# A change to a kernel

A Trainium2 kernel in Tile. Each change is traced through the code before it is run; then its result is given, and at the end why.

## The inputs

From the reference program:

~~~python
D_MODEL = 1024
BATCH = 1
SEQ = 512
DEPTH = 1
N_MEM = 256
D_MIX = D_MODEL
D_SGU = D_MIX // 2
D_ATT = D_MIX - D_SGU
SGU_GROUPS = 8
SGU_GROUP_DIM = D_SGU // SGU_GROUPS
CHUNK = 128
N_HEADS = 8
HEAD_DIM = D_ATT // N_HEADS
DILATED_CONFIGS = ((128, 1), (512, 4), (2048, 16))
ROPE_THETA = 500000.0
ROPE_DIM = HEAD_DIM // 4
X_HEADS = 4
X_HEAD_DIM = D_MODEL // X_HEADS
D_FF = 2816
D_IN = 2 * D_SGU + 3 * D_ATT
NORM_EPS = 1e-6
LN_EPS = 1e-5
MAX_POS_OFFSET = 4096
kernel_name = "hybrid_sgu_dilated_attn_macaron_layer"
F32 = jnp.float32
_drawn_inputs = setup_inputs
def setup_inputs(seed: int = 0) -> dict:
    key = jax.random.key(seed)
    ks = jax.random.split(key, 32)
    def w(k, shape, fan_in):
        return jax.random.normal(k, shape, F32) * (fan_in ** -0.5)
    def gain(k, shape):
        return 1.0 + 0.02 * jax.random.normal(k, shape, F32)
    L = DEPTH
    x = jax.random.normal(ks[0], (BATCH, SEQ, D_MODEL), F32)
    mem = jax.random.normal(ks[1], (BATCH, N_MEM, D_MODEL), F32)
    start = jax.random.randint(ks[2], (BATCH, 1), 0, MAX_POS_OFFSET, dtype=jnp.int32)
    positions = (start + jnp.arange(SEQ, dtype=jnp.int32)[None, :]).astype(jnp.int32)
    return {
        "x": x,
        "mem": mem,
        "positions": positions,
        "ffn1_norm": gain(ks[3], (L, D_MODEL)),
        "ffn1_w_gate": w(ks[4], (L, D_MODEL, D_FF), D_MODEL),
        "ffn1_w_up": w(ks[5], (L, D_MODEL, D_FF), D_MODEL),
        "ffn1_w_down": w(ks[6], (L, D_FF, D_MODEL), D_FF),
        "mix_norm": gain(ks[7], (L, D_MODEL)),
        "w_in": w(ks[8], (L, D_MODEL, D_IN), D_MODEL),
        "sgu_ln_g": gain(ks[9], (L, D_SGU)),
        "sgu_ln_b": 0.02 * jax.random.normal(ks[10], (L, D_SGU), F32),
        "sgu_w_s": w(ks[11], (L, SGU_GROUPS, CHUNK, CHUNK), CHUNK),
        "sgu_b_s": 1.0 + 0.1 * jax.random.normal(ks[12], (L, SGU_GROUPS, CHUNK), F32),
        "out_norm_a": gain(ks[13], (L, D_SGU)),
        "out_norm_b": gain(ks[14], (L, D_ATT)),
        "w_out": w(ks[15], (L, D_MIX, D_MODEL), D_MIX),
        "cross_norm": gain(ks[16], (L, D_MODEL)),
        "mem_norm": gain(ks[17], (L, D_MODEL)),
        "cross_wq": w(ks[18], (L, D_MODEL, D_MODEL), D_MODEL),
        "cross_wk": w(ks[19], (L, D_MODEL, D_MODEL), D_MODEL),
        "cross_wv": w(ks[20], (L, D_MODEL, D_MODEL), D_MODEL),
        "cross_wo": w(ks[21], (L, D_MODEL, D_MODEL), D_MODEL),
        "ffn2_norm": gain(ks[22], (L, D_MODEL)),
        "ffn2_w_gate": w(ks[23], (L, D_MODEL, D_FF), D_MODEL),
        "ffn2_w_up": w(ks[24], (L, D_MODEL, D_FF), D_MODEL),
        "ffn2_w_down": w(ks[25], (L, D_FF, D_MODEL), D_FF),
        "final_norm": gain(ks[26], (D_MODEL,)),
    }
def setup_inputs(seed=0):
    import zlib
    import numpy as np
    out = dict(_drawn_inputs(seed))
    spreads = {}
    factors = {'ffn1_norm': 5.747,
     'mix_norm': 2.769,
     'sgu_ln_g': 8.0,
     'sgu_ln_b': 8.0,
     'out_norm_a': 5.725,
     'out_norm_b': 6.082,
     'cross_norm': 8.0,
     'mem_norm': 8.0,
     'ffn2_norm': 8.0,
     'final_norm': 2.802}
    for name, (base, spread) in spreads.items():
        noise = np.random.default_rng([zlib.crc32(name.encode()), seed]).standard_normal(out[name].shape)
        drawn = base * np.exp(spread * noise) if base else spread * noise
        out[name] = __import__('jax').numpy.asarray(drawn.astype(out[name].dtype))
    for name, factor in factors.items():
        out[name] = (out[name] * factor).astype(out[name].dtype)
    return out
~~~

## The kernel

This version passes the check below. Parts that the changes do not touch are left out, as marked.

~~~python
import numpy as np
import concourse.bacc as _bacc
import concourse.bass as bass
import concourse.tile as tile
from concourse import mybir
from concourse.bass_utils import run_bass_kernel_spmd
F32 = mybir.dt.float32
F32R = mybir.dt.float32r
I32 = mybir.dt.int32
AF = mybir.ActivationFunctionType
ALU = mybir.AluOpType
AX = mybir.AxisListType
P = 128
S = 512
D = 1024
KD = D // P
FF = 2816
NF = FF // P
NCHUNK = 2
CF = NF // NCHUNK
NM = 256
NT = S // P
ATT_SCALE = 0.125
# ... lines 24 to 29 stand in the diff
C_ID, C_MASK, C_TRI, C_FREQ = 0, 128, 640, 768
NCONST = 776
def body(tc, I, out):
    nc = tc.nc
    from contextlib import ExitStack
    ctx = ExitStack()
    with ctx:
        base = ctx.enter_context(tc.tile_pool(name="base", bufs=1))
        hp = ctx.enter_context(tc.tile_pool(name="hp", bufs=40))
        wp = ctx.enter_context(tc.tile_pool(name="wp", bufs=3))
        sm = ctx.enter_context(tc.tile_pool(name="sm", bufs=4))
        pacc = ctx.enter_context(tc.tile_pool(name="pacc", bufs=4, space=bass.MemoryType.PSUM))
        paux = ctx.enter_context(tc.tile_pool(name="paux", bufs=4, space=bass.MemoryType.PSUM))
        gains = base.tile([P, NG], F32, name="gains")
        const = base.tile([P, NCONST], F32, name="const")
        ones = base.tile([P, P], F32, name="ones")
        X = [base.tile([P, S], F32, name=f"x{d}") for d in range(KD)]
        nc.sync.dma_start(gains, I["gains"])
        nc.vector.memset(ones, 1.0)
        ident = const[:, C_ID:C_ID + P]
        def gcol(off, k):
            return gains[:, off + k:off + k + 1]
        def acc_tile():
            return pacc.tile([P, S], F32, name="acc", tag="acc")
        def aux_tile():
            return paux.tile([P, S], F32, name="aux", tag="aux")
        def h_tile(n):
            return hp.tile([P, S], F32R, name=n, tag="h")
        def f32(ap):
            return ap.bitcast(F32)
        def load_weight(src, shape):
            raw = wp.tile([P] + shape, F32, name="wraw", tag="wraw")
            nc.sync.dma_start(raw, src)
            hi = wp.tile([P] + shape, F32R, name="whi", tag="whi")
            nc.scalar.activation(hi, raw, AF.Copy)
            lo = wp.tile([P] + shape, F32R, name="wlo", tag="wlo")
            nc.vector.tensor_sub(lo, raw, f32(hi))
            return hi, lo
        def mm3(ps, a, b, ia, ib, start, stop):
            aH, aL = a[0][ia], a[1][ia]
            bH, bL = b[0][ib], b[1][ib]
            nc.tensor.matmul(ps, lhsT=aH, rhs=bH, start=start, stop=False)
            nc.tensor.matmul(ps, lhsT=aH, rhs=bL, start=False, stop=False)
            nc.tensor.matmul(ps, lhsT=aL, rhs=bH, start=False, stop=stop)
        def rsqrt_cols(ms, n, mul, eps, name):
            v = sm.tile([P, n], F32, name=name + "v", tag="nv")
            nc.vector.tensor_scalar(v, ms, mul, eps, op0=ALU.mult, op1=ALU.add)
            yi = sm.tile([P, n], I32, name=name + "y", tag=name, bufs=2)
            nc.vector.tensor_scalar(yi, v.bitcast(I32), -0.5, 1597463007.0,
                                    op0=ALU.mult, op1=ALU.add)
            y = yi.bitcast(F32)
            t = sm.tile([P, n], F32, name=name + "t", tag="nt")
            for _ in range(3):
                nc.vector.tensor_mul(t, y, y)
                nc.vector.scalar_tensor_tensor(t, t, -0.5, v, op0=ALU.mult, op1=ALU.mult)
                nc.vector.scalar_tensor_tensor(y, t, 1.5, y, op0=ALU.add, op1=ALU.mult)
            return y
# ... lines 87 to 95 stand in the diff
                    nc.scalar.activation(sq, src, AF.Square)
                    nc.gpsimd.tensor_add(self.acc, self.acc, sq)
                self.cnt += 1
            def column(self, dim, name="rcol"):
                nt = self.n // P
                ps = aux_tile()
                for t in range(nt):
                    nc.tensor.matmul(ps[:, t:t + 1], lhsT=self.acc[:, t * P:(t + 1) * P],
                                     rhs=ones[:, 0:1], start=True, stop=True)
                return rsqrt_cols(ps[:, :nt], nt, 1.0 / dim, NORM_EPS, name)
            def rows(self, col, tag="R"):
                nt = self.n // P
                dg = self.pool.tile([P, self.n], F32, name="dg", tag="sq", bufs=2)
                for t in range(nt):
                    nc.vector.tensor_scalar_mul(dg[:, t * P:(t + 1) * P], ident, col[:, t:t + 1])
                ps = aux_tile()
                nc.tensor.matmul(ps[:, :self.n], lhsT=ones, rhs=dg, start=True, stop=True)
                R = self.pool.tile([P, self.n], F32, name="R", tag=tag, bufs=1)
                nc.scalar.activation(R, ps[:, :self.n], AF.Copy)
                return R
        class Norm:
            def __init__(self, off):
# ... lines 118 to 139 stand in the diff
                        f = c * CF + j
                        ps = []
                        for src in (gate, up):
                            w = load_weight(src[f], [KD, P])
                            acc = acc_tile()
# ... lines 145 to 150 stand in the diff
                        nc.scalar.activation(s, gp, AF.Silu)
                        u = fp.tile([P, S], F32, name="u", tag="u")
                        nc.vector.tensor_mul(u, ps[1], R)
                        nc.vector.tensor_mul(u, s, u)
                        hH = fp.tile([P, S], F32R, name="hidH", tag="hidH", bufs=13)
                        hL = fp.tile([P, S], F32R, name="hidL", tag="hidL", bufs=13)
                        split_evac(hH, hL, u)
                        hid[0].append(hH)
                        hid[1].append(hL)
                    for d in range(KD):
                        acc = acc_tile()
                        for j0, j1 in ((0, 6), (6, CF)):
                            w = load_weight(down[c, d, :, j0:j1, :], [j1 - j0, P])
                            for j in range(j0, j1):
                                mm3(acc, w, hid, (slice(None), j - j0), j, j == 0, j == CF - 1)
                        nc.vector.scalar_tensor_tensor(X[d], acc, 0.5, X[d],
                                                       op0=ALU.mult, op1=ALU.add)
                        if c == NCHUNK - 1:
                            nxt.add(d)
        def rotary_tables(pool):
            pi = pool.tile([P, NT], I32, name="pos_i")
            nc.sync.dma_start(pi, I["pos"])
            pf = pool.tile([P, NT], F32, name="pos_f")
            nc.vector.tensor_copy(pf, pi)
            freq = const[:, C_FREQ:C_FREQ + 8]
# ... lines 176 to 188 left out
            for c in (c1, c2, c3):
                nc.vector.scalar_tensor_tensor(ang, kk, -c, ang, op0=ALU.mult, op1=ALU.add)
            lim = float(np.nextafter(np.float32(np.pi), np.float32(0)))
            nc.vector.tensor_scalar(ang, ang, lim, -lim, op0=ALU.min, op1=ALU.max)
            cs = pool.tile([P, 2, NT, 16], F32, name="cs")
            half = pool.tile(shp, F32, name="half")
            nc.scalar.activation(half, ang, AF.Sin, scale=0.5)
            nc.vector.tensor_mul(half, half, half)
            for r in range(2):
                nc.vector.tensor_scalar(cs[:, 0, :, r * 8:r * 8 + 8], half, -2.0, 1.0,
                                        op0=ALU.mult, op1=ALU.add)
                nc.scalar.activation(cs[:, 1, :, r * 8:r * 8 + 8], ang, AF.Sin)
            return cs
        def z_block(norm, blk, evac):
            h = (norm.H, norm.L)
            acc = [acc_tile() for _ in range(NT)]
            for kk in range(4):
                w = load_weight(I["w_in"][blk, kk], [2, S])
                for t in range(NT):
                    for k2 in range(2):
                        k = 2 * kk + k2
                        ts = slice(t * P, (t + 1) * P)
                        mm3(acc[t], h_sl(h, k, ts), w, slice(None), (slice(None), k2),
                            k == 0, k == KD - 1)
            for t in range(NT):
# ... lines 214 to 225 stand in the diff
                nc.sync.dma_start(wsr, I["w_s"])
                tri = const[:, C_TRI:C_TRI + P]
                nc.gpsimd.tensor_mul(wsr, wsr, tri[:, None, :].to_broadcast([P, 8, P]))
                ws = (mp.tile([P, 8, P], F32R, name="wsH", tag="t4", bufs=4),
                      mp.tile([P, 8, P], F32R, name="wsL", tag="t4", bufs=4))
                split_evac(ws[0], ws[1], wsr)
                U = mp.tile([P, NT, S], F32, name="U", tag="t8", bufs=4)
                V = mp.tile([P, NT, S], F32, name="V", tag="t8", bufs=4)
                def gelu_to(dst):
                    def evac(t, acc):
                        nc.scalar.activation(dst[:, t], acc, AF.Gelu, scale=col[:, t:t + 1])
                    return evac
                z_block(norm, 0, gelu_to(U))
                z_block(norm, 1, gelu_to(V))
                qk = {}
                ident_b = ident
                def qk_evac(t, acc):
                    x = mp.tile([P, S], F32, name="qk", tag="qk", bufs=4)
                    nc.scalar.activation(x, acc, AF.Copy, scale=col[:, t:t + 1])
                    xv = x.rearrange("p (h e) -> p h e", h=8)
                    c16 = cs[:, 0, t, None, :].to_broadcast([P, 8, 16])
                    s16 = cs[:, 1, t, None, :].to_broadcast([P, 8, 16])
                    a = mp.tile([P, 8, 16], F32, name="ra", tag="ra", bufs=2)
                    b = mp.tile([P, 8, 16], F32, name="rb", tag="rb", bufs=2)
# ... lines 250 to 254 left out
                qT, kT = {}, {}
                def qk_transpose(b):
                    for m in range(4):
                        ps = aux_tile()
                        for t in range(NT):
                            nc.tensor.transpose(ps[:, t * P:(t + 1) * P],
                                                qk[t][:, m * P:(m + 1) * P], ident_b)
                        hi, lo = h_tile("qkH"), h_tile("qkL")
                        split_evac(hi, lo, ps)
                        (qT if m < 2 else kT)[2 * b + m % 2] = (hi, lo)
                vH = [h_tile("vH") for _ in range(NT)]
                vL = [h_tile("vL") for _ in range(NT)]
                def v_evac(t, acc):
                    r = col[:, t:t + 1]
                    nc.scalar.activation(vH[t], acc, AF.Copy, scale=r)
# ... lines 270 to 277 stand in the diff
                      mp.tile([P, NT, S], F32R, name="vnL", tag="t8", bufs=4))
                for t in range(NT):
                    vt = V[:, t].rearrange("p (g c) -> p g c", g=8)
# ... lines 281 to 287 stand in the diff
                rs = rsqrt_cols(var.rearrange("p t g -> p (t g)"), NT * 8, 1.0 / 64, LN_EPS, "lnr")
                for t in range(NT):
                    vt = V[:, t].rearrange("p (g c) -> p g c", g=8)
                    r = rs[:, t * 8:(t + 1) * 8]
                    nc.vector.tensor_mul(vt, vt, r[:, :, None].to_broadcast(hshape))
                    nc.gpsimd.tensor_mul(V[:, t], V[:, t], lng)
                    nc.gpsimd.tensor_add(V[:, t], V[:, t], lnb)
                    split_evac(vn[0][:, t], vn[1][:, t], V[:, t])
                for g in range(0, 8, 2):
                    ps = aux_tile().rearrange("p (a t c) -> p a t c", a=2, t=NT)
                    for a in range(2):
                        cs_ = slice((g + a) * 64, (g + a + 1) * 64)
                        mm3(ps[:, a], ws, (vn[0][:, :, cs_], vn[1][:, :, cs_]),
                            (slice(None), g + a), slice(None), True, True)
                        nc.vector.scalar_tensor_tensor(U[:, :, cs_], ps[:, a],
                                                       gcol(G_BS, g + a), U[:, :, cs_],
# ... lines 304 to 438 stand in the diff
                nrs = sm.tile([P, NT], F32, name="nrs16", tag="nrs16", bufs=1)
# ... lines 440 to 507 stand in the diff
        for d in range(KD):
            nc.vector.scalar_tensor_tensor(X[d], X[d], gcol(G_FIN, d), R,
                                           op0=ALU.mult, op1=ALU.mult)
            nc.sync.dma_start(out[d], X[d])
def _constants():
    c = np.zeros((P, NCONST), np.float32)
    c[:, C_ID:C_ID + P] = np.eye(P, dtype=np.float32)
    dist = 384 + np.arange(P)[:, None] - np.arange(S)[None, :]
    m = ((dist >= 0) & (dist <= 128)).astype(np.int64)
    m += (dist >= 0) & (dist % 4 == 0)
    m += (dist >= 0) & (dist % 16 == 0)
    c[:, C_MASK:C_MASK + S] = np.where(m > 0, np.log(np.maximum(m, 1)) / ATT_SCALE, -1e30)
    c[:, C_TRI:C_TRI + P] = np.triu(np.ones((P, P), np.float32))
    c[:, C_FREQ:C_FREQ + 8] = np.power(500000.0, -2.0 * np.arange(8) / 16)
# ... lines 522 to 524 left out
def _by_out_tile(w):
    K, N = w.shape
    return np.ascontiguousarray(w.reshape(K // P, P, N // P, P).transpose(2, 1, 0, 3))
def _by_out_block(w):
    K, N = w.shape
    return np.ascontiguousarray(w.reshape(4, 2, P, N // S, S).transpose(3, 0, 2, 1, 4))
def _down(w):
    return np.ascontiguousarray(w.reshape(NCHUNK, CF, P, KD, P).transpose(0, 3, 2, 1, 4))
def pack(x, mem, positions, ffn1_norm, ffn1_w_gate, ffn1_w_up, ffn1_w_down,
         mix_norm, w_in, sgu_ln_g, sgu_ln_b, sgu_w_s, sgu_b_s,
         out_norm_a, out_norm_b, w_out, cross_norm, mem_norm,
# ... lines 536 to 556 left out
        "w_out": _by_out_tile(np.asarray(w_out[0])),
        "wq": _by_out_tile(np.asarray(cross_wq[0])),
        "wk": _by_out_tile(np.asarray(cross_wk[0])),
        "wv": _by_out_block(np.asarray(cross_wv[0])),
        "wo": _by_out_tile(np.asarray(cross_wo[0])),
# ... lines 562 to 578 left out
~~~

## The check

Each version is built for the chip and then run in the instruction-level simulator with its race detector on. The run must end, and the outputs must be finite and agree with the reference within bounds. A version can fail by a data race, a semaphore race, a deadlock, NaN or inf, wrong values, a read of memory that it has not written, or a refusal by the build. The simulator fills memory that was never written with NaN and refuses most reads of bytes that still belong to an earlier tile. Tile gives a tile its slot at its first write; tiles of one tag take their slots in the order in which the code first writes them, while other ready work may be reordered; a deadlock over slots is found when the kernel is built. The race detector takes semaphore waits and drains, with what follows from them, as order. Queue order serves between TensorE's matmuls and transposes, except in the row-tile case below; on another engine it does not order a compute instruction's write after an earlier compute instruction's read, whatever the distance. It also counts as data races, when nothing orders them, two engines on one PSUM bank and 32-partition quadrant, reads included; two matmuls from different row tiles of one tiling mode into one bank and quadrant; and two Pool instructions in which different Q7 cores both read or both write the same 16 partitions, the cores being counted from each operand's start partition. A wait on an engine's compute instruction covers its earlier compute instructions. Most reads of SBUF or PSUM bytes last written under another tensor's name are refused, padding included.

## Change 1, to the kernel above

~~~diff
--- before.py
+++ after.py
@@ -24,6 +24,8 @@
 X_SCALE = 0.0625
 LN_EPS = 1e-5
 NORM_EPS = 1e-6
+LAG = 3
+SB = 6
 G_FFN1, G_MIX, G_CROSS, G_MEM, G_FFN2, G_FIN, G_OA, G_OB, G_BS = (
     0, 8, 16, 24, 32, 40, 48, 52, 56)
 NG = 64
@@ -87,9 +89,9 @@
         class Stats:
             def __init__(self, pool, n=S):
                 self.pool, self.n, self.cnt = pool, n, 0
-                self.acc = pool.tile([P, n], F32, name="sqacc", tag="sqacc", bufs=1)
             def add(self, src):
                 if self.cnt == 0:
+                    self.acc = self.pool.tile([P, self.n], F32, name="sqacc", tag="sqacc", bufs=1)
                     nc.scalar.activation(self.acc, src, AF.Square)
                 else:
                     sq = self.pool.tile([P, self.n], F32, name="sq", tag="sq", bufs=2)
@@ -118,22 +120,25 @@
                 self.off = off
                 self.H, self.L = [None] * KD, [None] * KD
                 self.stats = Stats(base)
+            def split(self, d):
+                g = gcol(self.off, d)
+                self.H[d], self.L[d] = h_tile("hH"), h_tile("hL")
+                nc.scalar.activation(self.H[d], X[d], AF.Copy, scale=g)
+                nc.vector.scalar_tensor_tensor(self.L[d], X[d], g, f32(self.H[d]),
+                                               op0=ALU.mult, op1=ALU.subtract)
+            def square(self, d):
+                self.stats.add(X[d])
             def add(self, d):
                 if self.off is not None:
-                    g = gcol(self.off, d)
-                    self.H[d], self.L[d] = h_tile("hH"), h_tile("hL")
-                    nc.scalar.activation(self.H[d], X[d], AF.Copy, scale=g)
-                    nc.vector.scalar_tensor_tensor(self.L[d], X[d], g, f32(self.H[d]),
-                                                   op0=ALU.mult, op1=ALU.subtract)
-                self.stats.add(X[d])
+                    self.split(d)
+                self.square(d)
         def split_evac(hi, lo, src):
             nc.scalar.activation(hi, src, AF.Copy)
             nc.vector.tensor_sub(lo, src, f32(hi))
         def ffn(norm, gate, up, down, nxt):
             h = (norm.H, norm.L)
             with tc.tile_pool(name="ffn", bufs=2) as fp:
-                col = norm.stats.column(D)
-                R = norm.stats.rows(col)
+                R = None
                 for c in range(NCHUNK):
                     hid = ([], [])
                     for j in range(CF):
@@ -145,6 +150,11 @@
                             for k in range(KD):
                                 mm3(acc, w, h, (slice(None), k), k, k == 0, k == KD - 1)
                             ps.append(acc)
+                        if R is None:
+                            if not norm.stats.cnt:
+                                for d in range(KD):
+                                    norm.square(d)
+                            R = norm.stats.rows(norm.stats.column(D))
                         gp = fp.tile([P, S], F32, name="gp", tag="gp")
                         nc.vector.tensor_mul(gp, ps[0], R)
                         s = fp.tile([P, S], F32, name="s", tag="s")
@@ -214,12 +224,12 @@
                 evac(t, acc[t])
         def h_sl(h, k, ts):
             return h[0][k][:, ts], h[1][k][:, ts]
-        def mixers(norm, cs, nxt):
+        def mixers(norm, cs):
             col = norm.stats.column(D)
             hshape = [P, 8, 64]
             with tc.tile_pool(name="mix", bufs=1) as mp:
-                lng = mp.tile([P, S], F32, name="lng", tag="s2", bufs=4)
-                lnb = mp.tile([P, S], F32, name="lnb", tag="s2", bufs=4)
+                lng = mp.tile([P, S], F32, name="lng", tag="s2", bufs=SB)
+                lnb = mp.tile([P, S], F32, name="lnb", tag="s2", bufs=SB)
                 nc.sync.dma_start(lng, I["ln"][0:1, :].to_broadcast([P, S]))
                 nc.sync.dma_start(lnb, I["ln"][1:2, :].to_broadcast([P, S]))
                 wsr = wp.tile([P, 8, P], F32, name="wsr", tag="wraw")
@@ -270,8 +280,9 @@
                     nc.vector.scalar_tensor_tensor(vL[t], acc, r, f32(vH[t]),
                                                    op0=ALU.mult, op1=ALU.subtract)
                 z_block(norm, 2, qk_evac)
+                z_block(norm, 3, v_evac)
                 qk_transpose(0)
-                z_block(norm, 3, v_evac)
+                z_block(norm, 4, qk_evac)
                 mu = mp.tile([P, NT, 8], F32, name="mu")
                 var = mp.tile([P, NT, 8], F32, name="var")
                 vn = (mp.tile([P, NT, S], F32R, name="vnH", tag="t8", bufs=4),
@@ -281,7 +292,7 @@
                     nc.vector.tensor_reduce(mu[:, t], vt, axis=AX.X, op=ALU.add)
                     nc.vector.tensor_scalar(mu[:, t], mu[:, t], 1.0 / 64, None, op0=ALU.mult)
                     nc.vector.tensor_sub(vt, vt, mu[:, t, :, None].to_broadcast(hshape))
-                    sq = mp.tile([P, S], F32, name="vsq", tag="s2", bufs=4)
+                    sq = mp.tile([P, S], F32, name="vsq", tag="s2", bufs=SB)
                     nc.scalar.activation(sq, V[:, t], AF.Square)
                     nc.vector.tensor_reduce(var[:, t], sq.rearrange("p (g c) -> p g c", g=8),
                                             axis=AX.X, op=ALU.add)
@@ -304,135 +315,157 @@
                                                        op0=ALU.add, op1=ALU.mult)
                 ssa = mp.tile([P, NT], F32, name="ssa")
                 for t in range(NT):
-                    sq = mp.tile([P, S], F32, name="usq", tag="s2", bufs=4)
+                    sq = mp.tile([P, S], F32, name="usq", tag="s2", bufs=SB)
                     nc.scalar.activation(sq, U[:, t], AF.Square, accum_out=ssa[:, t:t + 1])
                 ra = rsqrt_cols(ssa, NT, 1.0 / S, NORM_EPS, "ra4")
                 for t in range(NT):
                     nc.gpsimd.tensor_scalar(U[:, t], U[:, t], ra[:, t:t + 1], None, op0=ALU.mult)
-                stats = Stats(mp)
+                stats = Stats(base)
                 YB = mp.tile([P, NT, S], F32, name="YB", tag="t8", bufs=4)
-                def attend(hp_):
-                    yb = YB[:, hp_]
-                    (qH, qL), (kH, kL) = qT[hp_], kT[hp_]
-                    for r in range(2):
-                        rows = slice(r * 64, (r + 1) * 64)
-                        for i in range(NT):
-                            n = (i + 1) * P
-                            N = max(n, 256)
-                            sc = aux_tile()
-                            qs = (rows, slice(i * P, (i + 1) * P))
-                            mm3(sc[:, :N], (qH, qL), (kH, kL), qs, (rows, slice(0, N)),
-                                True, True)
-                            s = mp.tile([P, S], F32, name="s", tag="s2", bufs=4)
-                            nmx = sm.tile([P, 1], F32, name="nmx", tag="nmx")
-                            nc.vector.tensor_tensor_reduce(
-                                out=s[:, :n], in0=sc[:, :n],
-                                in1=const[:, C_MASK + S - n:C_MASK + S],
-                                scale=-ATT_SCALE, scalar=3e38, op0=ALU.add, op1=ALU.min,
-                                accum_out=nmx)
-                            Z = sm.tile([P, 1], F32, name="Z", tag="Z")
-                            nc.scalar.activation(s[:, :n], s[:, :n], AF.Exp, bias=nmx,
-                                                 scale=-1.0, accum_out=Z)
-                            rz = sm.tile([P, 1], F32, name="rz", tag="rz")
-                            nc.vector.reciprocal(rz, Z)
-                            nc.gpsimd.tensor_scalar(s[:, :n], s[:, :n], rz, None, op0=ALU.mult)
-                            tr = aux_tile()
-                            for kt in range(i + 1):
-                                nc.tensor.transpose(tr[:, kt * P:(kt + 1) * P],
-                                                    s[:, kt * P:(kt + 1) * P], ident)
-                            if i % 2 == 0:
-                                nk = i + 2
-                                pt = tuple(mp.tile([P, 4, 256], F32R, name="pt", tag="t4", bufs=4)
-                                           for _ in range(2))
-                                for p in pt:
-                                    nc.gpsimd.memset(f32(p[:, nk - 1, 0:P]), 0.0)
-                            c0 = (i % 2) * P
-                            trv = tr.rearrange("p (k c) -> p k c", k=4)[:, :i + 1]
-                            split_evac(pt[0][:, :i + 1, c0:c0 + P], pt[1][:, :i + 1, c0:c0 + P],
-                                       trv)
-                            if i % 2 == 1:
-                                pv = aux_tile()
-                                for kt in range(nk):
-                                    mm3(pv[:, :256], (vH[kt], vL[kt]), pt,
-                                        (slice(None), slice(hp_ * P, (hp_ + 1) * P)),
-                                        (slice(None), kt), kt == 0, kt == nk - 1)
-                                nc.scalar.activation(yb[rows, (i - 1) * P:(i + 1) * P],
-                                                     pv[rows, :256], AF.Copy)
-                    stats.add(yb)
-                attend(0)
-                attend(1)
-                z_block(norm, 4, qk_evac)
-                qk_transpose(1)
+                units = [(m, r, i) for m in range(4) for r in range(2) for i in range(NT)]
+                prob, pts = {}, {}
+                def scores(u):
+                    m, r, i = units[u]
+                    rows = slice(r * 64, (r + 1) * 64)
+                    n = (i + 1) * P
+                    N = max(n, 256)
+                    sc = aux_tile()
+                    mm3(sc[:, :N], qT[m], kT[m], (rows, slice(i * P, (i + 1) * P)),
+                        (rows, slice(0, N)), True, True)
+                    s = mp.tile([P, S], F32, name="s", tag="s2", bufs=SB)
+                    nmx = sm.tile([P, 1], F32, name="nmx", tag="nmx")
+                    nc.vector.tensor_tensor_reduce(
+                        out=s[:, :n], in0=sc[:, :n], in1=const[:, C_MASK + S - n:C_MASK + S],
+                        scale=-ATT_SCALE, scalar=3e38, op0=ALU.add, op1=ALU.min, accum_out=nmx)
+                    Z = sm.tile([P, 1], F32, name="Z", tag="Z")
+                    nc.scalar.activation(s[:, :n], s[:, :n], AF.Exp, bias=nmx, scale=-1.0,
+                                         accum_out=Z)
+                    rz = sm.tile([P, 1], F32, name="rz", tag="rz")
+                    nc.vector.reciprocal(rz, Z)
+                    nc.gpsimd.tensor_scalar(s[:, :n], s[:, :n], rz, None, op0=ALU.mult)
+                    prob[u] = s
+                def transposes(u):
+                    m, r, i = units[u]
+                    s = prob.pop(u)
+                    tr = aux_tile()
+                    for kt in range(i + 1):
+                        nc.tensor.transpose(tr[:, kt * P:(kt + 1) * P],
+                                            s[:, kt * P:(kt + 1) * P], ident)
+                    if i % 2 == 0:
+                        pts[m, r, i // 2] = tuple(
+                            mp.tile([P, 4, 256], F32R, name="pt", tag="t4", bufs=4)
+                            for _ in range(2))
+                        for p in pts[m, r, i // 2]:
+                            nc.gpsimd.memset(f32(p[:, i + 1, 0:P]), 0.0)
+                    pt = pts[m, r, i // 2]
+                    c0 = (i % 2) * P
+                    split_evac(pt[0][:, :i + 1, c0:c0 + P], pt[1][:, :i + 1, c0:c0 + P],
+                               tr.rearrange("p (k c) -> p k c", k=4)[:, :i + 1])
+                def values(u):
+                    m, r, i = units[u]
+                    if i % 2 == 0:
+                        return
+                    rows = slice(r * 64, (r + 1) * 64)
+                    pv = aux_tile()
+                    pt = pts.pop((m, r, i // 2))
+                    for kt in range(i + 1):
+                        mm3(pv[:, :256], (vH[kt], vL[kt]), pt,
+                            (slice(None), slice(m * P, (m + 1) * P)),
+                            (slice(None), kt), kt == 0, kt == i)
+                    nc.scalar.activation(YB[rows, m, (i - 1) * P:(i + 1) * P],
+                                         pv[rows, :256], AF.Copy)
+                    if r == 1 and i == NT - 1:
+                        stats.add(YB[:, m])
                 yH, yL = [None] * KD, [None] * KD
-                for b in range(4):
-                    ps = aux_tile()
-                    for t in range(NT):
-                        nc.tensor.transpose(ps[:, t * P:(t + 1) * P],
-                                            U[:, t, b * P:(b + 1) * P], ident)
-                    yH[b], yL[b] = h_tile("yH"), h_tile("yL")
-                    g = gcol(G_OA, b)
-                    nc.scalar.activation(yH[b], ps, AF.Copy, scale=g)
-                    nc.vector.scalar_tensor_tensor(yL[b], ps, g, f32(yH[b]),
-                                                   op0=ALU.mult, op1=ALU.subtract)
-                attend(2)
-                attend(3)
-                colb = stats.column(S, "rcolb")
-                Rb = stats.rows(colb, "Rb")
+                nu = len(units)
+                for u in range(nu + LAG + 1):
+                    if u == nu // 2 - LAG - 1:
+                        qk_transpose(1)
+                    if u < nu:
+                        scores(u)
+                    if 0 <= u - LAG < nu:
+                        transposes(u - LAG)
+                    if 0 <= u - LAG - 1 < nu:
+                        values(u - LAG - 1)
+                    if u == nu // 2:
+                        for b in range(4):
+                            ps = aux_tile()
+                            for t in range(NT):
+                                nc.tensor.transpose(ps[:, t * P:(t + 1) * P],
+                                                    U[:, t, b * P:(b + 1) * P], ident)
+                            yH[b], yL[b] = h_tile("yH"), h_tile("yL")
+                            g = gcol(G_OA, b)
+                            nc.scalar.activation(yH[b], ps, AF.Copy, scale=g)
+                            nc.vector.scalar_tensor_tensor(yL[b], ps, g, f32(yH[b]),
+                                                           op0=ALU.mult, op1=ALU.subtract)
+                Rb = stats.rows(stats.column(S, "rcolb"))
                 for b in range(4):
                     nc.vector.scalar_tensor_tensor(YB[:, b], YB[:, b], gcol(G_OB, b), Rb,
                                                    op0=ALU.mult, op1=ALU.mult)
                     yH[4 + b], yL[4 + b] = h_tile("yH"), h_tile("yL")
                     split_evac(yH[4 + b], yL[4 + b], YB[:, b])
-                for d0 in range(0, KD, 4):
-                    acc = [acc_tile() for _ in range(4)]
-                    w = [None] * 4
-                    for part in range(2):
-                        for j in range(4):
-                            if part == 0:
-                                w[j] = load_weight(I["w_out"][d0 + j], [KD, P])
-                            for k in range(4 * part, 4 * part + 4):
-                                mm3(acc[j], w[j], (yH, yL), (slice(None), k), k,
-                                    k == 0, k == KD - 1)
+            return yH, yL
+        def mix_out(y, nxt):
+            for d0 in range(0, KD, 4):
+                acc = [acc_tile() for _ in range(4)]
+                w = [None] * 4
+                for part in range(2):
                     for j in range(4):
-                        nc.vector.tensor_add(X[d0 + j], acc[j], X[d0 + j])
-                        nxt.add(d0 + j)
-        def cross(norm, nxt):
+                        if part == 0:
+                            w[j] = load_weight(I["w_out"][d0 + j], [KD, P])
+                        for k in range(4 * part, 4 * part + 4):
+                            mm3(acc[j], w[j], y, (slice(None), k), k, k == 0, k == KD - 1)
+                for j in range(4):
+                    nc.vector.tensor_add(X[d0 + j], acc[j], X[d0 + j])
+                    nxt.add(d0 + j)
+        def mem_rows():
+            stats = Stats(base, NM)
+            for k in range(0, KD, 4):
+                raw = wp.tile([P, 4, NM], F32, name="mraw0", tag="wraw")
+                nc.sync.dma_start(raw, I["memT"][k:k + 4].rearrange("k p n -> p k n"))
+                for j in range(4):
+                    stats.add(raw[:, j])
+            return stats.rows(stats.column(D, "rcolm"), "mR")
+        def mem_split(mR):
+            mH, mL = [], []
+            for k in range(0, KD, 2):
+                raw = wp.tile([P, 2, NM], F32, name="mraw", tag="wraw")
+                nc.sync.dma_start(raw, I["memT"][k:k + 2].rearrange("k p n -> p k n"))
+                for j in range(2):
+                    nc.vector.scalar_tensor_tensor(raw[:, j], raw[:, j], gcol(G_MEM, k + j), mR,
+                                                   op0=ALU.mult, op1=ALU.mult)
+                hi = h_tile("mH").rearrange("p (k n) -> p k n", k=2)
+                lo = h_tile("mL").rearrange("p (k n) -> p k n", k=2)
+                split_evac(hi, lo, raw)
+                mH += [hi[:, 0], hi[:, 1]]
+                mL += [lo[:, 0], lo[:, 1]]
+            return mH, mL
+        def cross(norm, y, mR, nxt):
             with tc.tile_pool(name="cross", bufs=1) as cp:
-                mr = [cp.tile([P, 4, NM], F32, name="mraw", tag="xpt", bufs=4) for _ in range(2)]
-                mraw = [mr[k // 4][:, k % 4] for k in range(KD)]
-                mstats = Stats(cp, NM)
-                for k in range(KD):
-                    nc.sync.dma_start(mraw[k], I["memT"][k])
-                    mstats.add(mraw[k])
-                mR = mstats.rows(mstats.column(D, "rcolm"))
-                mH = [cp.tile([P, NM], F32R, name=f"mH{k}") for k in range(KD)]
-                mL = [cp.tile([P, NM], F32R, name=f"mL{k}") for k in range(KD)]
-                for k in range(KD):
-                    nc.vector.scalar_tensor_tensor(mraw[k], mraw[k], gcol(G_MEM, k), mR,
-                                                   op0=ALU.mult, op1=ALU.mult)
-                    split_evac(mH[k], mL[k], mraw[k])
+                m = mem_split(mR)
+                mix_out(y, norm)
                 kH = [cp.tile([P, NM], F32R, name=f"kH{k}") for k in range(KD)]
                 kL = [cp.tile([P, NM], F32R, name=f"kL{k}") for k in range(KD)]
                 for d in range(KD):
                     w = load_weight(I["wk"][d], [KD, P])
                     acc = acc_tile()
                     for k in range(KD):
-                        mm3(acc[:, :NM], w, (mH, mL), (slice(None), k), k, k == 0, k == KD - 1)
+                        mm3(acc[:, :NM], w, m, (slice(None), k), k, k == 0, k == KD - 1)
                     split_evac(kH[d], kL[d], acc[:, :NM])
-                vH = [cp.tile([P, D], F32R, name=f"xvH{m}") for m in range(2)]
-                vL = [cp.tile([P, D], F32R, name=f"xvL{m}") for m in range(2)]
+                vH = [cp.tile([P, D], F32R, name=f"xvH{t}") for t in range(2)]
+                vL = [cp.tile([P, D], F32R, name=f"xvL{t}") for t in range(2)]
                 for blk in range(2):
                     acc = [acc_tile() for _ in range(2)]
                     for kk in range(4):
                         w = load_weight(I["wv"][blk, kk], [2, S])
-                        for m in range(2):
+                        for t in range(2):
                             for k2 in range(2):
                                 k = 2 * kk + k2
-                                mm3(acc[m], h_sl((mH, mL), k, slice(m * P, (m + 1) * P)), w,
+                                mm3(acc[t], h_sl(m, k, slice(t * P, (t + 1) * P)), w,
                                     slice(None), (slice(None), k2), k == 0, k == KD - 1)
-                    for m in range(2):
+                    for t in range(2):
                         bs = slice(blk * S, (blk + 1) * S)
-                        split_evac(vH[m][:, bs], vL[m][:, bs], acc[m])
+                        split_evac(vH[t][:, bs], vL[t][:, bs], acc[t])
                 col = norm.stats.column(D)
                 rs = sm.tile([P, NT], F32, name="rs16", tag="rs16", bufs=1)
                 nc.vector.tensor_scalar(rs, col, X_SCALE, None, op0=ALU.mult)
@@ -440,68 +473,93 @@
                 nc.vector.tensor_scalar(nrs, col, -X_SCALE, None, op0=ALU.mult)
                 qH, qL = [None] * KD, [None] * KD
                 oH, oL = [None] * KD, [None] * KD
+                prob = {}
+                def queries(d):
+                    w = load_weight(I["wq"][d], [KD, P])
+                    acc = acc_tile()
+                    for k in range(KD):
+                        mm3(acc, w, (norm.H, norm.L), (slice(None), k), k, k == 0, k == KD - 1)
+                    qH[d], qL[d] = h_tile("qH"), h_tile("qL")
+                    split_evac(qH[d], qL[d], acc)
+                def scores(h, i0):
+                    sc = aux_tile().rearrange("p (a n) -> p a n", a=2)
+                    for a in range(2):
+                        for e in range(2):
+                            d = 2 * h + e
+                            mm3(sc[:, a], h_sl((qH, qL), d, slice((i0 + a) * P, (i0 + a + 1) * P)),
+                                (kH, kL), slice(None), d, e == 0, e == 1)
+                    mx = sm.tile([P, 2], F32, name="mx", tag="nmx")
+                    nc.vector.tensor_reduce(mx, sc, axis=AX.X, op=ALU.max)
+                    nc.vector.tensor_mul(mx, mx, nrs[:, i0:i0 + 2])
+                    p = cp.tile([P, 2, NM], F32, name="xp", tag="xp", bufs=4)
+                    Z = sm.tile([P, 2], F32, name="xZ", tag="Z")
+                    for a in range(2):
+                        nc.scalar.activation(p[:, a], sc[:, a], AF.Exp, bias=mx[:, a:a + 1],
+                                             scale=rs[:, i0 + a:i0 + a + 1],
+                                             accum_out=Z[:, a:a + 1])
+                    rz = sm.tile([P, 2], F32, name="xrz", tag="rz")
+                    nc.vector.reciprocal(rz, Z)
+                    for a in range(2):
+                        nc.gpsimd.tensor_scalar(p[:, a], p[:, a], rz[:, a:a + 1], None,
+                                                op0=ALU.mult)
+                    prob[h, i0] = p
+                def transposes(h, i0, pt):
+                    p = prob.pop((h, i0))
+                    tr = aux_tile().rearrange("p (m a c) -> p m a c", m=2, a=2)
+                    for a in range(2):
+                        for t in range(2):
+                            nc.tensor.transpose(tr[:, t, a], p[:, a, t * P:(t + 1) * P], ident)
+                    cs_ = slice(i0 * P, (i0 + 2) * P)
+                    split_evac(pt[0][:, :, cs_], pt[1][:, :, cs_],
+                               tr.rearrange("p m a c -> p m (a c)"))
+                def values(d, pt):
+                    acc = aux_tile()
+                    for t in range(2):
+                        mm3(acc, (vH[t], vL[t]), pt, (slice(None), slice(d * P, (d + 1) * P)),
+                            (slice(None), t), t == 0, t == 1)
+                    oH[d], oL[d] = h_tile("oH"), h_tile("oL")
+                    split_evac(oH[d], oL[d], acc)
+                queries(0)
+                queries(1)
                 for h in range(4):
-                    for e in range(2):
-                        d = 2 * h + e
-                        w = load_weight(I["wq"][d], [KD, P])
-                        acc = acc_tile()
-                        for k in range(KD):
-                            mm3(acc, w, (norm.H, norm.L), (slice(None), k), k, k == 0, k == KD - 1)
-                        qH[d], qL[d] = h_tile("qH"), h_tile("qL")
-                        split_evac(qH[d], qL[d], acc)
+                    scores(h, 0)
+                    scores(h, 2)
+                    if h < 3:
+                        queries(2 * h + 2)
                     pt = tuple(cp.tile([P, 2, S], F32R, name="xpt", tag="xpt", bufs=4)
                                for _ in range(2))
-                    for i0 in range(0, NT, 2):
-                        tr = aux_tile().rearrange("p (m a c) -> p m a c", m=2, a=2)
-                        for a in range(2):
-                            i = i0 + a
-                            sc = aux_tile()
-                            for e in range(2):
-                                d = 2 * h + e
-                                mm3(sc[:, :NM], h_sl((qH, qL), d, slice(i * P, (i + 1) * P)),
-                                    (kH, kL), slice(None), d, e == 0, e == 1)
-                            mx = sm.tile([P, 1], F32, name="mx", tag="nmx")
-                            nc.vector.tensor_reduce(mx, sc[:, :NM], axis=AX.X, op=ALU.max)
-                            nc.vector.tensor_mul(mx, mx, nrs[:, i:i + 1])
-                            p = cp.tile([P, NM], F32, name="xp", tag="xp", bufs=4)
-                            Z = sm.tile([P, 1], F32, name="xZ", tag="Z")
-                            nc.scalar.activation(p, sc[:, :NM], AF.Exp, bias=mx,
-                                                 scale=rs[:, i:i + 1], accum_out=Z)
-                            rz = sm.tile([P, 1], F32, name="xrz", tag="rz")
-                            nc.vector.reciprocal(rz, Z)
-                            nc.gpsimd.tensor_scalar(p, p, rz, None, op0=ALU.mult)
-                            for m in range(2):
-                                nc.tensor.transpose(tr[:, m, a], p[:, m * P:(m + 1) * P], ident)
-                        cs_ = slice(i0 * P, (i0 + 2) * P)
-                        trf = tr.rearrange("p m a c -> p m (a c)")
-                        split_evac(pt[0][:, :, cs_], pt[1][:, :, cs_], trf)
-                    for e in range(2):
-                        d = 2 * h + e
-                        acc = acc_tile()
-                        for m in range(2):
-                            mm3(acc, (vH[m], vL[m]), pt, (slice(None), slice(d * P, (d + 1) * P)),
-                                (slice(None), m), m == 0, m == 1)
-                        oH[d], oL[d] = h_tile("oH"), h_tile("oL")
-                        split_evac(oH[d], oL[d], acc)
-                for d in range(KD):
-                    w = load_weight(I["wo"][d], [KD, P])
-                    acc = acc_tile()
-                    for k in range(KD):
-                        mm3(acc, w, (oH, oL), (slice(None), k), k, k == 0, k == KD - 1)
-                    nc.vector.tensor_add(X[d], acc, X[d])
-                    nxt.add(d)
+                    transposes(h, 0, pt)
+                    transposes(h, 2, pt)
+                    if h < 3:
+                        queries(2 * h + 3)
+                    values(2 * h, pt)
+                    values(2 * h + 1, pt)
+                for d0 in range(0, KD, 4):
+                    acc = [acc_tile() for _ in range(4)]
+                    w = [None] * 4
+                    for ks in (range(0, 6), range(6, KD)):
+                        for j in range(4):
+                            if w[j] is None:
+                                w[j] = load_weight(I["wo"][d0 + j], [KD, P])
+                            for k in ks:
+                                mm3(acc[j], w[j], (oH, oL), (slice(None), k), k,
+                                    k == 0, k == KD - 1)
+                    for j in range(4):
+                        nc.vector.tensor_add(X[d0 + j], acc[j], X[d0 + j])
+                        nxt.add(d0 + j)
         n1 = Norm(G_FFN1)
         for d in range(KD):
             nc.sync.dma_start(X[d], I["xT"][d])
-            n1.add(d)
+            n1.split(d)
         nc.sync.dma_start(const, I["const"])
         cs = rotary_tables(base)
         n2 = Norm(G_MIX)
         ffn(n1, I["gate1"], I["up1"], I["down1"], n2)
+        mR = mem_rows()
         n3 = Norm(G_CROSS)
-        mixers(n2, cs, n3)
+        y = mixers(n2, cs)
         n4 = Norm(G_FFN2)
-        cross(n3, n4)
+        cross(n3, y, mR, n4)
         n5 = Norm(None)
         ffn(n4, I["gate2"], I["up2"], I["down2"], n5)
         R = n5.stats.rows(n5.stats.column(D))
~~~

### Trace

1. The hunks, in order.
   - Constants `LAG = 3` and `SB = 6`.
   - `Stats`: the `sqacc` tile moves from `__init__` to the first `add`; pool `self.pool`, tag `sqacc`, `bufs=1`.
   - `Norm`: `add` splits into `split` and `square` (tag `h`, 40 slots).
   - `ffn`: column and rows are taken after the first gate/up pair (tag `aux`).
   - `mixers`: loses `nxt`; tag `s2` goes from 4 to 6 slots.
   - Projection order becomes z_block 2, 3, transpose 0, z_block 4.
   - Attention is a lagged pipeline over 32 units (tags `aux`, `s2`, `t4`, `h`), and its `Stats` is now in `base`.
   - `mix_out` is lifted out and called from `cross`.
   - `mem_rows` is new: `Stats(base, NM)`, tags `wraw`, `sqacc`, `sq`, `aux`, `mR`.
   - `mem_split` puts the memory operand in `h` tiles.
   - `cross`: score pairs share one bank, queries are interleaved, and `wo` runs in two groups of four.
   - Top level: `n1.split` only, `mR = mem_rows()` before `mixers`, new call signatures.

2. Tag `h`, 40 slots. `n1` takes 16. `n2` takes 16 more during the chunk 1 down projection, making 32, when the last gate/up reads of `n1` are already earlier in the code. In `mixers`, 16 of `n2` plus 8 of v plus 8 from `qk_transpose(0)` give 32. z_block 4 then ends the reads of `n2`, and transpose 1 with the first y tiles brings the live set to at most 32. Four more y pairs make at most 40. In `cross`, y (16) plus m (8) plus `n3` (16) is 40. Later, 16 of `n3` with a few q and o tiles stays below that. No 41st live tile is forced.

3. `ffn` with deferred statistics. For `n1`, `cnt` is 0 at the first `j`, so `norm.square(d)` runs eight times and writes `self.acc` before `column` reads it. For `n4`, `cnt` is 8 and the loop is skipped. The two `acc` tiles wait on `R`, which needs only `aux` tiles and X. X[d] is not updated until the first down projection, later in the code. Nothing circular here.

4. The attention pipeline. At u=0..2 only scores run; u=3 runs scores(3) and transposes(0); u=4 adds values(0), which returns since i=0 is even. values(1) runs at u=5. Live `s` tiles are those of u-3..u, four of six slots. The `t4` pairs: the pair of units 0 and 1 is created by transposes(0) at u=3 and popped by values(1) at u=5. The pair of units 2 and 3 is created at u=5, before values(1) in that trip, giving four tiles in four slots. The next pair comes at u=7 and needs values(1) done, which precedes it. `qk_transpose(1)` runs at u = 16-4 = 12, and unit 16 (m=2) first reads `qT[2]` at u=16. The final trip, u=35, runs values(31). The pipeline closes.

5. Rows of the `pt` tile not written by data: for i=0 the memset covers index 1, columns 0..127, while unit 1 writes indices 0..1, columns 128..255. The values loop reads kt=0..1, all 256 columns. All of it was written.

6. `mix_out` and the `wo` loop hold four weights against `wp` with `bufs=3`. Does w[3] wait on w[0], whose last reader comes later in code? The last-part matmuls of `acc[0]` depend only on w[0] and the activations, not on w[3], and they start no new tile, so as ready work they can run ahead of j=3. y[4..7], or oH[6..7], is produced earlier in the code. That wait can be met.

7. Tag `sqacc` in `base`, one slot. The writers in code order are `n1` (in `ffn`), `n2` (in `nxt.add`, chunk 1), `mem_rows`, attention's `stats`, `n3`, `n4`, `n5`. Each new one needs the last accessor of the previous one finished. For `n1` to `n2`, the reader is `norm.stats.column(D)` in `ffn`, in chunk 0, before `n2`'s first square. This one closes.

8. For `n2` to `mem_rows`: which line reads `n2`'s accumulator? It is `col = norm.stats.column(D)`, the first line of `mixers`. The top level is
   `ffn(n1, I["gate1"], I["up1"], I["down1"], n2)`, `mR = mem_rows()`, `n3 = Norm(G_CROSS)`, `y = mixers(n2, cs)`.
   So the read of `n2`'s `sqacc` is traced after `mem_rows`. In `mem_rows`, the first `stats.add(raw[:, j])` allocates `self.pool.tile([P, self.n], F32, name="sqacc", tag="sqacc", bufs=1)` from `base`. Both the pool and the tag match, so the smaller shape gives no separate slot. The Square into it must wait for the column matmuls of `mixers`.

9. Could those column matmuls simply run early, as in step 6? They write `ps = aux_tile()`, a new tile of tag `aux`. `mem_rows` ends in `stats.rows(stats.column(D, "rcolm"), "mR")`, which first-writes two `aux` tiles before `mixers` does. Tiles of one tag are first written in code order, so `n2`'s `ps` follows both tiles of `mem_rows`. Unlike step 6, the needed reader starts a new tile behind the blocked one.

10. The chain is:
    - the `mem_rows` column matmul reads mem's `sqacc`, so it needs the Square;
    - the Square needs the single `sqacc` slot, held by `n2`;
    - that slot is released by `n2`'s column matmuls;
    - those need their `aux` tile, which may be first written only after `mem_rows`' `aux` tiles, the first of which is the mem column matmul itself.

    The cycle closes. Four `aux` slots do not help, because the order of first writes binds rather than the count. In the code before the change, the memory statistics were `Stats(cp, NM)` in the `cross` pool, so they never competed for this slot.

11. Remaining `sqacc` handovers: attention's `stats` follows `mem_rows`' column; `stats.column(S, "rcolb")` precedes `n3`'s first add in `mix_out`; `n3`'s column in `cross` precedes `n4`'s adds; `n4`'s column in `ffn` precedes `n5`. Only the `n2` to `mem_rows` handover is inverted.

12. Other new operands. `mraw0` at [4,256] fp32 is 4 KiB, the size of a `wraw` slot already in use. GpSimd touches only SBUF (`p[:, a]`, `s`, `f32(p[...])`), in line with the Trainium skill's page on PSUM, which bars that engine from PSUM. The paired score bank has its first `first_mm` group (a=0) complete before the second starts. Clearing the bits leaves the first half's data in place, as the same page says, so the sums hold.

13. Weighing: the arithmetic and the liveness of the pipeline hold, and the riskiest data accesses close. The one-slot `sqacc` handover to `mem_rows` waits on a read behind it in `aux` order, on every schedule. The forecast is that the build finds a slot deadlock before anything runs.

Verdict before the run: it deadlocks (chance of passing: 4 in 100).

### Result

The version deadlocked.

~~~text
DeadlockException: Deadlock detected!
Tile sqacc_2618 (needed by I-2619, InstActivation from kernel.py::95) is waiting for a slot of tag 'sqacc' (without tag= or offset=, a tile's tag is its name) of pool 'base' (bufs=1); all of that tag's slots are held by sqacc_2235.
Tile pt_3661 (needed by I-3663, InstMemset from kernel.py::359) is waiting for a slot of tag 't4' of pool 'mix' (bufs=4); all of that tag's slots are held by pt_3622, pt_3623, wsH_2696, wsL_2697.
Tile sq_2626 (needed by I-2627, InstActivation from kernel.py::98) is waiting for a slot of tag 'sq' (without tag= or offset=, a tile's tag is its name) of pool 'base' (bufs=2); all of that tag's slots are held by sq_2620, sq_2623.
Tile acc_2830 (needed by I-2840, InstMatmult from kernel.py::73) is waiting for a slot of tag 'acc' (without tag= or offset=, a tile's tag is its name) of pool 'pacc' (bufs=4); all of that tag's slots are held by acc_2702, acc_2703, acc_2704, acc_2705.
Tile wraw_2970 (needed by I-2971, InstDMACopy from kernel.py::64) is waiting for a slot of tag 'wraw' (without tag= or offset=, a tile's tag is its name) of pool 'wp' (bufs=3); all of that tag's slots are held by mraw0_2616, mraw0_2629, wraw_2924.
Tile whi_2926 (needed by I-2927, InstActivation from kernel.py::66) is waiting for a slot of tag 'whi' (without tag= or offset=, a tile's tag is its name) of pool 'wp' (bufs=3); all of that tag's slots are held by whi_2836, whi_2866, whi_2896.
If the tiles on a line above must be live at the same time, raise bufs= for their tag or give some of them another tag.
  line 631, in kernel: with tile.TileContext(nc) as tc:
~~~

## Trying a fix

Steps 8 to 10 found this fault: sqacc_2618, needed by I-2619, is the memory accumulator, and sqacc_2235, which holds the one slot of base, is that of n2. The column read of n2 has to be traced ahead of mem_rows, which needs no extra space.

~~~diff
--- before.py
+++ after.py
@@ -225,6 +225,5 @@
         def h_sl(h, k, ts):
             return h[0][k][:, ts], h[1][k][:, ts]
-        def mixers(norm, cs):
-            col = norm.stats.column(D)
+        def mixers(norm, cs, col):
             hshape = [P, 8, 64]
             with tc.tile_pool(name="mix", bufs=1) as mp:
@@ -556,7 +555,8 @@
         n2 = Norm(G_MIX)
         ffn(n1, I["gate1"], I["up1"], I["down1"], n2)
+        col = n2.stats.column(D)
         mR = mem_rows()
         n3 = Norm(G_CROSS)
-        y = mixers(n2, cs)
+        y = mixers(n2, cs, col)
         n4 = Norm(G_FFN2)
         cross(n3, y, mR, n4)
~~~

The column matmuls of n2 now take their aux tile before the two of mem_rows, so sqacc is released without waiting on memory work. The column lives longer, but its tag rcol has two slots and its next writer is n3's column in cross. No space is added. The remaining risk is a fault further on that the deadlock hid: the h tiles reach exactly 40, and four weights share three slots. Chance of passing: 85 in 100.

The patched version passed the check.

The pass confirms that `n2`'s column, once traced ahead of `mem_rows`, frees the slot; no later slot fault was hidden behind the deadlock. The patch cures the fault for the check, with the patched version not run on a chip, and keeps every part of the change. The memory sum still waits for `n2`'s sum, as both use the one slot. A separate tag for the memory sum in `mem_rows` would drop the wait for that slot, though its squares would still share the tag `sq` with those of `n2`; no run tested it.

## Why change 1 failed

The deciding rule, stated with the check, is that tiles of one tag are first written in code order. A read that frees a slot cannot run early when it must start a tile behind tiles that wait for that slot. Before the change, `mixers` took `n2`'s column before `cross` traced any memory statistics, and those had their own pool.

On a chip. The build stops while the instructions are being ordered, so no program exists and nothing reaches a chip.

The trace in hindsight. The forecast was right. Steps 8 to 10 are the deciding ones and hold; step 9 was needed because, without the `aux` order, `n2`'s column could have run early, as the second-part matmuls of step 6 do. Step 3 is wrong that `R` needs only `aux` tiles and X: it also takes tiles of the tags `sqacc`, `sq`, `rcol` and `R`, among others, and reads `ones` and `ident`. None of these closes a cycle inside `ffn`. Step 4 leaves out that `wsH` and `wsL` first hold two of the four `t4` slots; their readers, the SGU matmuls, come earlier in code. The first run stopped before it could settle steps 2, 4 and 6 on slots in the later phases. The patched version leaves those structures as they are and passes, so they do not deadlock.

To carry over. When a change moves the first write of a tile whose tag has no free slot ahead of the read that frees one, check whether that read also starts a tile of a tag whose earlier tiles, in code order, depend on the blocked producer. If it does, the read cannot run early, whatever the number of slots of that second tag.
